# A change to a kernel

A Trainium2 kernel in raw Bass. Each change is traced through the code before it is run; then its result is given, and at the end why.

## The inputs

From the reference program:

~~~python
D_MODEL = 1024
BATCH = 1
SEQ = 1024
DEPTH = 2
BRANCH_WIDTH = 512
N_BRANCHES = 3
NORM_EPS = 1e-6
RWKV_HEADS = 8
RWKV_HEAD_DIM = 64
RWKV_WIDTH = RWKV_HEADS * RWKV_HEAD_DIM
RWKV_DECAY_LORA = 64
RWKV_AAA_LORA = 64
RWKV_VRES_LORA = 32
RWKV_GN_EPS = 64e-5
RWKV_SHIFT_SIZES = (RWKV_WIDTH, RWKV_WIDTH, RWKV_WIDTH, RWKV_DECAY_LORA, RWKV_AAA_LORA)
RWKV_SHIFT_COLS = 3 * RWKV_WIDTH + RWKV_DECAY_LORA + RWKV_AAA_LORA
GMLP_WIDTH = 512
GMLP_GROUPS = 8
GMLP_GROUP_DIM = GMLP_WIDTH // GMLP_GROUPS
GMLP_CHUNK = 128
GMLP_LN_EPS = 1e-5
MLA_HEADS = 8
MLA_Q_LORA = 384
MLA_KV_LORA = 256
MLA_NOPE = 64
MLA_ROPE = 32
MLA_V = 64
MLA_WIDTH = MLA_HEADS * MLA_V
ROPE_THETA = 10000.0
ATTN_BLOCK = 128
IN_SEG_SIZES = (RWKV_SHIFT_COLS, RWKV_WIDTH,
                GMLP_WIDTH, GMLP_WIDTH, GMLP_WIDTH,
                MLA_Q_LORA, MLA_KV_LORA, MLA_ROPE, MLA_WIDTH,
                N_BRANCHES * D_MODEL)
IN_COLS = sum(IN_SEG_SIZES)
~~~

The reference program's inputs, by name, type and shape:

~~~text
x: float32 [1, 1024, 1024]
positions: int32 [1, 1024]
w_in: float32 [2, 1024, 7968]
pre_norm: float32 [2, 1024]
post_norm: float32 [2, 1024]
rwkv_mu: float32 [2, 1664]
rwkv_w0: float32 [2, 512]
rwkv_w_up: float32 [2, 64, 512]
rwkv_a0: float32 [2, 512]
rwkv_a_up: float32 [2, 64, 512]
rwkv_k_k: float32 [2, 512]
rwkv_k_a: float32 [2, 512]
rwkv_r_k: float32 [2, 8, 64]
rwkv_ln_w: float32 [2, 512]
rwkv_ln_b: float32 [2, 512]
rwkv_v0: float32 [1, 512]
rwkv_v_down: float32 [1, 1024, 32]
rwkv_v_up: float32 [1, 32, 512]
gmlp_ln_w: float32 [2, 512]
gmlp_ln_b: float32 [2, 512]
gmlp_w_s: float32 [2, 8, 128, 128]
gmlp_b_s: float32 [2, 8, 128]
mla_q_norm: float32 [2, 384]
mla_w_uq: float32 [2, 384, 768]
mla_kv_norm: float32 [2, 256]
mla_w_ukv: float32 [2, 256, 1024]
w_branch: float32 [2, 3, 512, 1024]
w_out: float32 [2, 1024, 1024]
~~~

## The kernel

This version passes the check below. Parts that the changes do not touch are left out, as marked.

~~~python
import math
from contextlib import ExitStack
import numpy as np
import concourse.bass as bass
from concourse import mybir
F32 = mybir.dt.float32
F32R = mybir.dt.float32r
I32 = mybir.dt.int32
ACT = mybir.ActivationFunctionType
ALU = mybir.AluOpType
AX = mybir.AxisListType
P = 128
# ... lines 13 to 360 left out
                    nc.vector.tensor_scalar(fk[:, u, :], a[:, u, :], 1.0, pcol("k_a", i * 2 + u), ALU.subtract, ALU.mult).then_inc(s["f_done"], 1)
                for u in both:
                    dve.wait_ge(s["f_done"], i * 2 + u + 1)
                    dve.wait_ge(s["kk_raw"], i * 2 + u + 1)
                    k = row(mix, i * 2 + (u + 4))
                    nc.vector.scalar_tensor_tensor(k, fk[:, u, :], 1.0, k, ALU.add, ALU.mult).then_inc(s["k_done"], 1)
                for u in both:
                    dve.wait_ge(s["kk_raw"], i * 2 + u + 1)
                    dve.wait_ge(s["rn_done"], i * 2 + u + 1)
                    nc.vector.tensor_tensor(kk[:, u, :], kk[:, u, :], rn[:, u, :], ALU.mult).then_inc(s["kk_done"], 1)
                for u in both:
                    dve.wait_ge(s["vgated"], i * 2 + u + 1)
                    nc.vector.scalar_tensor_tensor(row(v, i * 2 + u), vg[:, u, :], g.pcol("flag", 0), row(mix, i * 2 + (u + 8)), ALU.mult, ALU.add)\
                        .then_inc(s["v_done"], 1)
                for u in both:
                    dve.wait_ge(s["k_done"], i * 2 + u + 1)
                    dve.wait_ge(s["v_done"], i * 2 + u + 1)
                    nc.vector.scalar_tensor_tensor(rk[:, u, :], row(mix, i * 2 + u), pcol("r_k", i * 2 + u), row(mix, i * 2 + (u + 4)),
                                                   ALU.mult, ALU.mult).then_inc(s["rk_done"], 1)
                for u in both:
                    dve.wait_ge(s["e_done"], i * 2 + u + 1)
                    nc.vector.memset(sg[:, u, :, 0:1], 0.0).then_inc(s["zeroed"], 1)
                    arj = ar[:, bass.ds(i * 2 + u, 1)].rearrange("p o c x t -> p (o c) x t")
                    nc.vector.scalar_tensor_tensor(arj[:, :, 0, :], ep[:, u, :, 0:CH], -1.0, chunks(kk[:, u, :]), ALU.mult, ALU.mult)
                    nc.vector.tensor_tensor(arj[:, :, 1, :], ep[:, u, :, 1:CH + 1], chunks(row(mix, i * 2 + u)), ALU.mult).then_inc(s["ar_done"], 1)
                for u in both:
                    dve.wait_ge(s["b_done"], i * 2 + u + 1)
                    dve.wait_ge(s["ar_done"], i * 2 + u + 1)
                    dve.wait_ge(s["rk_done"], i * 2 + u + 1)
                    nc.vector.tensor_tensor(chunks(row(mix, i * 2 + u)), em[:, u, :, 1:CH + 1], chunks(a[:, u, :]), ALU.mult)
                    nc.vector.tensor_tensor(row(decay, i * 2 + u)[:, 0:NC - 1], ep[:, u, 0:NC - 1, CH], em[:, u, 1:NC, 0], ALU.mult)
                    dve.wait_ge(s["rk_sum"], i * 2 + u + 1)
                    nc.vector.tensor_tensor(row(mix, i * 2 + (u + 8)), two(ps, 4 if u else 6), row(v, i * 2 + u), ALU.mult)\
                        .then_inc(s["step_done" if u else "first_done"], 1)
def rwkv_chunk_phase(nc, g, l, mix, ar, decay, v):
    with ExitStack() as ctx:
        def sb(name, *shape):
            return ctx.enter_context(nc.sbuf_tensor(name, [P, *shape], F32))
        bp, kp = sb("b_padded", NP, 2, CH), sb("k_padded", NP, 2, CH)
        a_in, v_in, bk_in = sb("a_in", NP, CH), sb("v_in", NP, CH), sb("bk_in", 2, NP, CH)
        am = g.y[:, 0:NP, :].rearrange("p j t -> p (j t)").rearrange("p (h x t) -> p h x t", h=NH, x=4)
        ab, xi = (mix[:, n, :].rearrange("p (h t) -> p h t", h=NH) for n in (12, 13))
        gi = sb("inverse", NH, CH)
        zm = sb("z_masked", NH, CH // 2)
        bkt, vt = sb("bk_tokens", 2, NH, HD), sb("v_tokens", NH, HD)
        bt, kt = bkt[:, 0], bkt[:, 1]
        ws, us = sb("w_in_sbuf", NH, HD), sb("u_in_sbuf", NH, HD)
        st, st2, sbd = sb("state", NP, HD), sb("state_sum", NP, HD), sb("state_diag", NP, 2, HD)
        ps = g.ps
        names = ("staged", "a_staged", "t_made", "t_ready", "a_made", "a_masked", "ab_made", "ab_ready", "g_ready", "x_made",
                 "x_ready", "z_made", "z_masked", "dg_made", "w_made", "w_ready", "u_made", "u_ready", "s_made", "state_ready",
                 "y_made", "y_ready", "unit_done", "s_added", "s_scaled")
        s = dict(zip(names, g.loop_sems(*["rc_" + n for n in names])))
        zeroed, padded, copied = g.sems("rc_zeroed rc_padded rc_v_copied")
        g.start()
        block = ctx.enter_context(nc.Block())
        bf, kf = mix[:, 0:NP, :], mix[:, NP:2 * NP, :]
        yf = bf
        def tokens(c):
            return bass.ds(c * CH, CH)
        def n_rows(lev):
            return CH if lev < 6 else HD
        def odd(ap, n):
            return ap.rearrange("p h (b two n) -> p h b two n", two=2, n=n)[:, :, :, 1, :]
        A_BANKS = (2, 6, 7)
        @block.sync
        def _(sp):
            sp.wait_ge(g.v_stored, l * 16 + 32)
            sp.sem_inc(copied, 1)
        @block.gpsimd
        def _(pool):
            nc.gpsimd.memset(bp[:, :, :, :], 0.0).then_inc(padded, 1)
            nc.gpsimd.memset(kp[:, :, :, :], 0.0).then_inc(padded, 1)
            pool.wait_ge(padded, 2)
            with pool.Fori(0, NC) as c:
                pool.wait_ge(s["a_staged"], c + 1)
                pool.wait_ge(s["a_made"], c * NH + 1)
                for half in range(2):
                    rows = slice(half * HD, half * HD + HD)
                    pool.wait_ge(s["staged"], c * 7 + 2 * half + 1)
# ... lines 441 to 446 stand in the diff
                pool.wait_ge(s["staged"], c * 7 + 8)
                pool.wait_ge(s["w_made"], c + 1)
                nc.gpsimd.tensor_copy(a_in[:, :, :], ar[:, :, bass.ds(c, 1), 0, :].rearrange("p j o t -> p j (o t)")).then_inc(s["a_staged"], 1)
        @block.tensor
        def _(pe):
            ident = g.con("ident")
            with pe.Fori(0, NC) as c:
                def token_major():
                    pe.wait_ge(s["staged"], c * 7 + 8)
                    pe.wait_ge(s["w_ready"], c + 1)
                    pe.wait_ge(s["u_ready"], c + 1)
                    for bank, tiles in ((5, v_in), (3, bk_in[:, 0]), (4, bk_in[:, 1])):
                        for j in range(NP):
                            mm = nc.tensor.transpose(ps[:, bank, j * P:(j + 1) * P], tiles[:, j, :], ident)
                        mm.then_inc(s["t_made"], 1)
                def transpose_a(q):
                    pe.wait_ge(s["a_masked"], c * NH + 4 * q + 5)
                    pe.wait_ge(s["s_added" if q else "y_ready"], c + 1)
                    for h in range(4 * q, 4 * q + 4):
                        mm = nc.tensor.transpose(ps[:, q, (h % 4) * CH:(h % 4 + 1) * CH], am[:, h, 0, :], ident)
                    mm.then_inc(s["ab_made"], 1)
                pe.wait_ge(s["staged"], c * 7 + 5)
                for h in range(NH):
                    if h >= 3:
                        pe.wait_ge(s["a_masked"], c * NH + h - 1)
                    bank = A_BANKS[h % 3]
                    moving = ar[:, h // 2, bass.ds(c, 1), :, :].rearrange("p o x t -> p (o x t)")
                    nc.tensor.matmul(ps[:, bank, 0:2 * CH], bp[:, h // 2, h % 2, :], moving, start=True, stop=True)
# ... lines 475 to 481 stand in the diff
                    pe.wait_ge(s["t_ready"], c * 3 + 4)
                    pe.wait_ge(s["state_ready"], c + 1)
                    for j in range(NP):
                        nc.tensor.matmul(ps[:, 4, j * P:(j + 1) * P], a_in[:, j, :], sbd[:, j, :, :].rearrange("p h i -> p (h i)"),
                                         start=j == 0, stop=False, skip_group_check=True)
                    for h in range(NH):
                        mm = nc.tensor.matmul(ps[:, 4, h * HD:(h + 1) * HD], am[:, h, 2, :], vt[:, h, :], start=False, stop=h == NH - 1,
                                              skip_group_check=True)
                    mm.then_inc(s["w_made"], 1)
                def make_xz(lev, q):
                    n = 1 << lev
                    pe.wait_ge(s["g_ready"], c * 14 + 2 * (lev - 1) + q + 2)
                    for h in range(4 * q, 4 * q + 4):
                        mm = nc.tensor.transpose(ps[:, 6 + q, (h % 4) * CH:(h % 4 + 1) * CH], gi[:, h, :], ident)
                    mm.then_inc(s["x_made"], 1)
                    if lev == 1:
                        pe.wait_ge(s["ab_ready"], c * 2 + q + 2)
                    for h in range(4 * q, 4 * q + 4):
                        mm = nc.tensor.matmul(ps[0:n_rows(lev), q, (h % 4) * HD:(h % 4 + 1) * HD], ab[:, h, 0:n_rows(lev)],
                                              odd(gi[:, h:h + 1, :], n).rearrange("p o b n -> p (o b) n"), start=True, stop=True)
                    mm.then_inc(s["z_made"], 1)
                def make_dg(lev, q):
                    pe.wait_ge(s["z_masked"], c * 12 + 2 * (lev - 1) + q + 2)
                    pe.wait_ge(s["x_ready"], c * 12 + 2 * (lev - 1) + q + 2)
                    for h in range(4 * q, 4 * q + 4):
# ... lines 507 to 514 stand in the diff
                        make_w()
                    else:
                        make_dg(lev - 1, 1)
                    make_dg(lev, 0)
                    make_xz(lev, 1)
                make_dg(6, 1)
                for j in range(NP):
                    nc.tensor.matmul(ps[:, 0, j * P:(j + 1) * P], sbd[:, j, :, :].rearrange("p h i -> p (h i)"),
                                     ar[:, j, bass.ds(c, 1), 1, :].rearrange("p o t -> p (o t)"), start=j == 0, stop=False,
                                     skip_group_check=True)
                def y_part(values, which, last):
                    for h in range(NH):
                        rows = slice((h % 2) * HD, (h % 2) * HD + HD)
                        mm = nc.tensor.matmul(ps[rows, 0, (h // 2) * P:(h // 2 + 1) * P], values[:, h, :], am[:, h, which, :],
                                              start=False, stop=last, skip_group_check=True)
                    return mm
                def s_part(tok, values, first):
                    for h in range(NH):
                        rows = slice((h % 2) * HD, (h % 2) * HD + HD)
                        mm = nc.tensor.matmul(ps[rows, 1, (h // 2) * HD:(h // 2 + 1) * HD], tok[:, h, :], values[:, h, :],
                                              start=first and h < 2, stop=not first, skip_group_check=True)
                    return mm
                y_part(vt, 3, False)
                pe.wait_ge(s["w_ready"], c + 2)
                pe.wait_ge(s["g_ready"], c * 14 + 15)
                for h in range(NH):
                    mm = nc.tensor.matmul(ps[:, 5, h * HD:(h + 1) * HD], gi[:, h, :], ws[:, h, :], start=True, stop=True)
                mm.then_inc(s["u_made"], 1)
                s_part(kt, vt, True)
                pe.wait_ge(s["u_ready"], c + 2)
                s_part(bt, us, False).then_inc(s["s_made"], 1)
                y_part(us, 1, True).then_inc(s["y_made"], 1)
        @block.scalar
        def _(act):
            with act.Fori(0, NC) as c:
                def copy_a(q):
                    act.wait_ge(s["ab_made"], c * 2 + q + 2)
                    nc.scalar.activation(ab[:, 4 * q:4 * q + 4, :].rearrange("p h t -> p (h t)"), ps[:, q, :], ACT.Copy).then_inc(s["ab_ready"], 1)
                copy_a(0)
                act.wait_ge(s["t_made"], c * 3 + 2)
                nc.scalar.activation(vt[:, :, :].rearrange("p h i -> p (h i)"), ps[:, 5, :], ACT.Copy).then_inc(s["t_ready"], 1)
                for n in range(2):
                    act.wait_ge(s["t_made"], c * 3 + n + 3)
                    nc.scalar.activation(bkt[:, n, :, :].rearrange("p h i -> p (h i)"), ps[:, 3 + n, :], ACT.Copy).then_inc(s["t_ready"], 1)
                copy_a(1)
                for lev in range(6):
                    if lev == 1:
                        act.wait_ge(s["w_made"], c + 2)
                        nc.scalar.activation(ws[:, :, :].rearrange("p h i -> p (h i)"), ps[:, 4, :], ACT.Copy).then_inc(s["w_ready"], 1)
                    for q in range(2):
                        act.wait_ge(s["x_made"], c * 12 + 2 * lev + q + 2)
                        nc.scalar.activation(xi[:, 4 * q:4 * q + 4, :].rearrange("p h t -> p (h t)"), ps[:, 6 + q, :], ACT.Copy)\
                            .then_inc(s["x_ready"], 1)
                act.wait_ge(s["u_made"], c + 2)
                nc.scalar.activation(us[:, :, :].rearrange("p h i -> p (h i)"), ps[:, 5, :], ACT.Copy).then_inc(s["u_ready"], 1)
                act.wait_ge(s["y_made"], c + 2)
                nc.scalar.activation(yf[:, :, tokens(c)], ps[:, 0, :].rearrange("p (j t) -> p j t", j=NP), ACT.Copy).then_inc(s["y_ready"], 1)
        @block.vector
        def _(dve):
            nc.vector.memset(st[:, :, :], 0.0).then_inc(zeroed, 1)
            nc.vector.memset(decay[:, :, NC - 1:NC], 0.0).then_inc(zeroed, 1)
            nc.vector.memset(sbd[:, :, :, :], 0.0).then_inc(zeroed, 1)
            dve.wait_ge(zeroed, 3)
            amask = g.con("amask")
            with dve.Fori(0, NC) as c:
                for h in range(NH):
                    dve.wait_ge(s["a_made"], c * NH + h + 2)
                    if h == 0:
                        dve.wait_ge(s["y_made"], c + 1)
                    nc.vector.tensor_tensor(am[:, h, :, :].rearrange("p x t -> p (x t)"), ps[:, A_BANKS[h % 3], :], amask, ALU.mult)\
                        .then_inc(s["a_masked"], 1)
                for q in range(2):
                    heads = slice(4 * q, 4 * q + 4)
                    dve.wait_ge(s["a_masked"], c * NH + 4 * q + 5)
                    nc.vector.tensor_tensor(gi[:, heads, :], am[:, heads, 0, :], bc(g.con("unit").unsqueeze(1), P, 4, CH), ALU.mult)\
                        .then_inc(s["unit_done"], 1)
                    dve.wait_ge(s["unit_done"], c * 2 + q + 2)
                    nc.vector.tensor_tensor(gi[:, heads, :], gi[:, heads, :], bc(g.con("ident").unsqueeze(1), P, 4, CH), ALU.add)\
                        .then_inc(s["g_ready"], 1)
                def mask_z(lev, q):
# ... lines 595 to 899 left out
def attention_phase(nc, g, l, lat, kr, v):
    with ExitStack() as ctx:
# ... lines 902 to 912 left out
        names = ("q_made", "k_made", "q_ready", "turn", "q_turned", "odd_turn", "odd_q_turned", "k_ready", "s_made", "masked", "maxed", "negated", "exped", "t_made",
# ... lines 914 to 930 left out
        def _(pe):
            ident = g.con("ident")
            with pe.Fori(0, NP) as j:
# ... lines 934 to 964 left out
                def turn(m):
# ... lines 966 to 969 left out
                    for n in range(groups[m]):
# ... lines 971 to 976 left out
                        mm.then_inc(s["t_made"], 1)
# ... lines 978 to 1002 left out
        def _(act):
            with act.Fori(0, NP) as j:
# ... lines 1005 to 1011 left out
                for m in range(UN):
# ... lines 1013 to 1015 left out
                    if m >= 2:
                        act.wait_ge(s["t_made"], j * GT + sum(groups[:m - 1]) + 1)
# ... lines 1018 to 1035 left out
        def _(dve):
# ... lines 1037 to 1039 left out
            with dve.Fori(0, NP) as j:
# ... lines 1041 to 1055 left out
                def turned_blocks(m):
                    c = unit[m][1]
                    for n in range(groups[m]):
                        dve.wait_ge(s["t_made"], j * GT + sum(groups[:m]) + n + 2)
# ... lines 1060 to 1141 left out
        def units(engine, unit, before=lambda n: None):
# ... lines 1143 to 1249 left out
        update = {}
# ... lines 1251 to 1559 left out
~~~

## The check

Each version is built for the chip and then run in the instruction-level simulator with its race detector on. The run must end, and the outputs must be finite and agree with the reference within bounds. A version can fail by a data race, a semaphore race, a deadlock, NaN or inf, wrong values, a read of memory that it has not written, or a refusal by the build. The simulator fills memory that was never written with NaN and refuses most reads of bytes that still belong to an earlier tile. The race detector takes semaphore waits and drains, with what follows from them, as order. Queue order serves between TensorE's matmuls and transposes, except in the row-tile case below; on another engine it does not order a compute instruction's write after an earlier compute instruction's read, whatever the distance. It also counts as data races, when nothing orders them, two engines on one PSUM bank and 32-partition quadrant, reads included; two matmuls from different row tiles of one tiling mode into one bank and quadrant; and two Pool instructions in which different Q7 cores both read or both write the same 16 partitions, the cores being counted from each operand's start partition. A wait on an engine's compute instruction covers its earlier compute instructions. Most reads of SBUF or PSUM bytes last written under another tensor's name are refused, padding included.

## Change 1, to the kernel above

~~~diff
--- before.py
+++ after.py
@@ -441,6 +441,7 @@
                     nc.gpsimd.tensor_copy(bp[rows, :, half, :], bf[rows, :, tokens(c)]).then_inc(s["staged"], 1)
                     nc.gpsimd.tensor_copy(kp[rows, :, half, :], kf[rows, :, tokens(c)]).then_inc(s["staged"], 1)
                 pool.wait_ge(s["staged"], c * 7 + 5)
+                pool.wait_ge(s["t_made"], c * 3 + 1)
                 nc.gpsimd.tensor_copy(v_in[:, :, :], v[:, :, tokens(c)]).then_inc(s["staged"], 1)
                 for n, src in enumerate((bf, kf)):
                     nc.gpsimd.tensor_copy(bk_in[:, n, :, :], src[:, :, tokens(c)]).then_inc(s["staged"], 1)
@@ -475,7 +476,7 @@
                     nc.tensor.matmul(ps[:, bank, 2 * CH:4 * CH], kp[:, h // 2, h % 2, :], moving, start=True, stop=True).then_inc(s["a_made"], 1)
                     if h == 5:
                         transpose_a(0)
-                        token_major()
+                token_major()
                 transpose_a(1)
                 def make_w():
                     pe.wait_ge(s["a_staged"], c + 2)
@@ -507,8 +508,6 @@
                         mm = nc.tensor.matmul(ps[0:n_rows(lev), 2 + q, (h % 4) * HD:(h % 4 + 1) * HD], xi[:, h, 0:n_rows(lev)], zm[:, h, :],
                                               start=True, stop=True)
                     mm.then_inc(s["dg_made"], 1)
-                for q in range(2):
-                    pe.wait_ge(s["ab_ready"], c * 2 + q + 2)
                 for lev in range(1, 7):
                     make_xz(lev, 0)
                     if lev == 1:
~~~

### Trace

1. Hunks in order.
 - Pool adds `pool.wait_ge(s["t_made"], c * 3 + 1)` before the `v_in` and `bk_in` copies.
 - PE moves `token_major()` (banks 5, 3, 4; reads `v_in`, `bk_in`; increments `t_made`) from inside `h == 5` to after the head loop.
 - PE drops two `ab_ready` waits (`c * 2 + q + 2`) ahead of the level loop.

2. Base of the counts. `staged` gets 4 + 1 + 2 = 7 increments a trip, and the first Pool wait on it is `c * 7 + 1`, which must pass at c=0 with nothing staged. The loop semaphores therefore stand at 1 on entry. `t_made` gets three a trip: 4 after c=0, 7 after c=1, 3c+4 after trip c. The new wait is 1 at c=0 (passes), 4 at c=1, 3c+1 at the last trip: every transpose of the previous trip.

3. Can Pool overwrite `v_in` while the previous trip's transposes still read it? Formerly the transposes preceded heads 6 and 7, so `pool.wait_ge(s["a_made"], c * NH + 1)` covered them. Now they follow the last `a_made`, so that wait no longer does. The added wait stands before the `v_in` copy, and both `bk_in` copies come later on Pool, so all three overwrites are ordered after the reads. `bp` and `kp` are written before the new wait, but their readers are the head matmuls, for which `a_made` at 8c+1 includes head 7.

4. Does the new wait form a cycle? At c=1 Pool needs `t_made` 4, from PE trip 0, whose `token_major` needs `staged` 8, `w_ready` 1 and `u_ready` 1. Pool reached 8 in trip 0 without needing anything later. Within trip 1, PE's head loop needs from Pool directly only `staged` 12 = 7+5, raised by the `bp`/`kp` copies before the new wait. The same holds for a middle or last trip, and c=0 passes on the entry value. As for a semaphore race, trip c's `t_made` increments need `staged` 7c+8, issued after the Pool wait; no later increment can meet it.

5. Heads 6 and 7 now run before the `w_ready`/`u_ready` waits. They write banks 2 and 6. Head 6 waits `a_masked` 8c+5, which is four masks plus the entry 1, so head 3's read of bank 2 is finished; head 7 waits 8c+6, so head 4's read of bank 6 is finished. Banks 3, 4 and 5 are not involved, so nothing leaned on the later waits.

6. Banks 5, 3, 4 at the new place: `w_ready` c+1 ends the ACT read of bank 4, `u_ready` c+1 that of bank 5. Bank 3 was last written by `make_dg(6, 1)`; PE's earlier wait `g_ready` at the previous trip's `c * 14 + 15` precedes this trip. `vt` and `bkt` are overwritten by ACT after `t_made`, whose transposes follow last trip's `s_part` and `y_part` in PE order.

7. ACT order: `copy_a(0)`, three token copies, `copy_a(1)`. PE issues `transpose_a(0)`, `token_major`, `transpose_a(1)` in that same order, none of them needing ACT results of this trip. No wait closes on itself there.

8. Removed `ab_ready` waits: what stood behind them? `make_xz(1, 0)` transposes `gi` into bank 6 first. Its `g_ready` wait 14c+2 is on a DVE instruction issued after all eight masks, so head 7's bank 6 read is covered. Its Z matmuls write bank 0 and read `ab` heads 0 to 3; `if lev == 1` still waits `ab_ready` 2c+2, the copy of that half.

9. The q=1 half: before `make_xz(1, 1)` come `make_w` (bank 4) and `make_dg(1, 0)` (bank 2). Neither reads `ab` nor touches bank 1. `make_w` waits `t_ready` 3c+4, so the ACT reads of banks 5, 3, 4 are done; that also serves `make_dg(1, 1)` on bank 3 and the U matmul on bank 5. `make_xz(1, 1)` then waits `ab_ready` 2c+3 before writing bank 1. Higher levels come after both in PE order.

10. Could a missing early wait stall ACT at `w_made`? ACT's lev 0 needs `x_made` for q=0 and q=1; PE gives q=1 after `make_w` and `make_dg(1, 0)`, which need `x_ready` q=0, and `z_masked` from DVE. ACT passes q=0 at once, then q=1, then finds `w_made` c+2. The body of `mask_z` is left out, and the change does not touch it.

11. `yf` shares bytes with `bf`: ACT writes chunk c after `y_made`, which follows PE's `staged` 7c+8 wait, so Pool's reads of that chunk are finished.

12. Forecast: a pass. The riskiest new access is Pool's rewrite of `v_in` and `bk_in` against the later transposes; `pool.wait_ge(s["t_made"], c * 3 + 1)` closes it. The removed waits are duplicated inside `make_xz`.

Verdict before the run: it passes the check (chance of passing: 94 in 100).

### Result

The version passed the check.

## Why change 1 passed

A near version failed with a data race:

~~~text
RaceCondition: Single-core race (core 0)
WRITE(v_in) without proper synchronization with prior op READ(v_in) which is PE instruction #749, but this WRITE is only synchronized with PE instructions through #748.
Prior Instruction I-1498 :  PE Matmult wait:S[s17]>=R[PE_tmp_1472] out=[dt.float32@ps_set+2560:[[4096, 128], [1, 128]]] in=[dt.float32@consts_set:[[2441, 128], [1, 128]], dt.float32@v_in_set:[[512, 128], [1, 128]]] start_tensor_calc=True stop_tensor_calc=True is_transpose=True tile_size=(128, 128) tile_position=(0, 0) 
[cut]
~~~

From that version to this one:

~~~diff
--- before.py
+++ after.py
@@ -442,4 +442,5 @@
                     nc.gpsimd.tensor_copy(kp[rows, :, half, :], kf[rows, :, tokens(c)]).then_inc(s["staged"], 1)
                 pool.wait_ge(s["staged"], c * 7 + 5)
+                pool.wait_ge(s["t_made"], c * 3 + 1)
                 nc.gpsimd.tensor_copy(v_in[:, :, :], v[:, :, tokens(c)]).then_inc(s["staged"], 1)
                 for n, src in enumerate((bf, kf)):
~~~

The weak place is Pool's refill of `v_in` and `bk_in` for the next trip. `token_major()` now follows the whole head loop, so its transposes come after the last `a_made` increment. Pool's `pool.wait_ge(s["a_made"], c * NH + 1)` then covers the previous trip's head matmuls but not the transposes. Before the change the transposes stood ahead of heads 6 and 7, so that same wait covered them.

The added `pool.wait_ge(s["t_made"], c * 3 + 1)` restores the order. From an entry value of 1 and three increments a trip, it asks for 4 at c=1, which is all three transpose groups of trip 0. It stands before all three copies.

The near version lacks only this line. Its message names WRITE(v_in) against READ(v_in) by PE instruction #749, while the write is synchronized only through #748. #749 is a transpose into `ps_set+2560`, which is 5 * 512, bank 5: the first `v_in` transpose. #748 is likely the last head matmul, which carries `a_made`.

The deciding rule is the check's: a wait on an engine's compute instruction covers its earlier compute instructions, not later ones. The message confirms it.

On a chip. No chip run of this version is shown, and a pass in the simulator leaves that open.

The trace in hindsight. The forecast was right. Step 3 decided it: it saw that the moved transposes leave the cover of `a_made` and that the `t_made` wait precedes all three overwrites; the near version's message shows the same pair. Steps 2 and 4 recount correctly: `t_made` is 4 after trip 0, and the trip's own increments need `staged` 7c+8, so the new wait neither cycles nor races. Steps 8 and 9 hold: `make_xz` keeps `ab_ready` 2c+2 and 2c+3. Step 6 (bank 3) and step 10 lean on DVE lines left out after `mask_z`; the pass settles those doubts for the simulator.

To carry over. When reads are moved later on one engine past the instruction whose increment a refilling engine waits on, check that the refill gets a wait on an increment at or after the moved reads, placed before every overwritten buffer.
